# Hybrid transformer layer with four token mixers and a gated feed-forward

A Trainium2 kernel in Tile, and a series of changes to it. Each change is traced through the code, then its result is given.

The kernel normalises the input, projects it into nine groups, and runs four mixers (`dsa`, `pool`, `fox`, `ssd`) as Python generators whose instructions are interleaved with the weight matmuls. Weights stream in through `raw` tiles and are split into high and low float32r halves, so each product is three matmuls accumulated in PSUM. The mixer outputs are projected, normalised and added to the residual, and a gated feed-forward of 44 feature tiles follows, ending in a down projection over two row blocks of 128 tokens. Tagged tiles share a fixed number of slots, tracked reads and writes order the engines, and around the second normalisation the Vector and Scalar engines are held to program order.

## The inputs

The reference program's inputs, by name, type and shape:

~~~text
x: float32 [1, 256, 2048]
meta_tokens: float32 [16, 2048]
norm_mix_pre: float32 [1, 2048]
norm_mix_post: float32 [1, 2048]
norm_ffn_pre: float32 [1, 2048]
norm_ffn_post: float32 [1, 2048]
w_in: float32 [1, 2048, 4564]
ssd_conv_w: float32 [1, 4, 1024]
ssd_conv_b: float32 [1, 1024]
ssd_dt_bias: float32 [1, 8]
ssd_a_log: float32 [1, 8]
ssd_d: float32 [1, 8]
ssd_norm: float32 [1, 512]
pool_w: float32 [1, 4, 128, 128]
pool_scale: float32 [1, 512]
fox_f_bias: float32 [1, 8]
dsa_kv_norm: float32 [1, 128]
dsa_w_uk: float32 [1, 8, 128, 64]
dsa_w_uv: float32 [1, 8, 128, 64]
w_out: float32 [1, 2048, 2048]
ffn_w_gate: float32 [1, 2048, 5632]
ffn_w_up: float32 [1, 2048, 5632]
ffn_conv_w: float32 [1, 3, 5632]
ffn_conv_b: float32 [1, 5632]
ffn_w_down: float32 [1, 5632, 2048]
~~~

## The kernel

This version passes the check below. Parts that the changes do not touch are left out, as marked.

~~~python
from contextlib import ExitStack
import concourse.bass as bass
from concourse import mybir
from concourse._compat import with_exitstack
F32 = mybir.dt.float32
F32R = mybir.dt.float32r
AF = mybir.ActivationFunctionType
ALU = mybir.AluOpType
AX = mybir.AxisListType
P = 128
NMETA = 16
SEQ = 256
L = NMETA + SEQ
LQ = SEQ + 2
D = 2048
KT = D // P
FFN = 5632
FT = FFN // P
H = 8
HD = 64
EPS = 1e-6
TOPK = 64
STEPS = 2
PRE = 4
OUT_CUTS = ((0, 256), (256, 256), (512, 512), (1024, 512), (1536, 512))
AHEAD = (1, 3, 4)
WARM = (11, 7, 7)
PIECES = (4, 2, 2, 2)
LATER = 1
BIG = 1e30
NOT_ADMISSIBLE = -3.0e38
TAKEN = -3.39e38
TAKEN_LIMIT = -3.2e38
SEG = ((0, 16), (16, 128), (144, 128))
SEGQ = ((0, 2), (2, 128), (130, 128))
C_GPRE, C_GPOST, C_GFFN = 0, 16, 32
C_CONVW, C_CONVB = 48, 80
C_SSDN, C_POOLS, C_KVN, C_DSKIP = 88, 92, 96, 97
C_FCW, C_FCB = 101, 101 + 3 * FT
C_MASK15 = C_FCB + FT
C_PARITY, C_MASK01, C_OWN = C_MASK15 + 1, C_MASK15 + 3, C_MASK15 + 5
NCOL = C_OWN + 8
C_SELFOX, C_SELSSD, C_SELTOK = 2 * P, 3 * P, 4 * P
NCST = 5 * P
W_IN_GROUPS = {
# ... lines 46 to 55 left out
G_IDX, G_DQ, G_XS, G_BC, G_FK, G_FQ, G_FV, G_Z, G_POOL = W_IN_GROUPS
ORDER = ("idx", "dq", "fk", "fq", "xs", "fv", "bc", "z", "pool")
NG = len(ORDER)
NARROW = (G_DQ, G_FQ, G_Z)
MIX_ROWS = {"dsa": 12, "fox": 8, "ssd": 0, "pool": 4}
MIX_ORDER = ("dsa", "pool", "fox", "ssd")
def bcast(ap, dims):
    return bass.AP(tensor=ap.tensor, offset=ap.offset, ap=[ap.ap[0], *dims])
@with_exitstack
def hybrid_layer(ctx: ExitStack, tc, t):
    nc = tc.nc
    mm = nc.tensor.matmul
    act = nc.scalar.activation
    V = nc.vector
    G = nc.gpsimd
    const = ctx.enter_context(tc.tile_pool(name="const", bufs=1))
    wpool = ctx.enter_context(tc.tile_pool(name="wpool", bufs=1))
    dram = ctx.enter_context(tc.tile_pool(name="dram", bufs=1, space=bass.MemoryType.DRAM))
    pacc = ctx.enter_context(tc.tile_pool(name="pacc", bufs=4, space=bass.MemoryType.PSUM))
    pmix = ctx.enter_context(tc.tile_pool(name="pmix", bufs=4, space=bass.MemoryType.PSUM))
    pin = tc.keep_in_program_order
    def acc():
        return pacc.tile([P, 512], F32, tag="acc", name="acc")
    def mix_ps():
        return pmix.tile([P, 512], F32, tag="mx", name="mx")
    cols = const.tile([P, NCOL], F32, name="cols")
    rows = const.tile([P, 32], F32, name="rows")
    cst = const.tile([P, NCST], F32, name="cst")
    ident, upper = cst[:, 0:P], cst[:, P:2 * P]
    sel_fox, sel_ssd, sel_tok = (cst[0:16, c:c + P] for c in (C_SELFOX, C_SELSSD, C_SELTOK))
    ones = const.tile([P, P], F32, name="ones")
    V.memset(ones, 1.0)
    def col(c):
        return cols[:, c:c + 1]
    queue = []
# ... lines 91 to 94 left out
    NJ = FT // 4
# ... lines 96 to 101 left out
    def load(i):
        if i >= len(queue) or i in raws:
            return
        raws[i] = wpool.tile([P, 2048], F32, tag="raw", bufs=3, name="raw")
        n = PIECES[i] if i < 4 else 1
        for q in range(n):
            c = slice(2048 * q // n, 2048 * (q + 1) // n)
            if i < 3:
                k = slice(4 * q // n, 4 * (q + 1) // n)
                nc.sync.dma_start(xr[i][:, k, :], t["xT"][:, 4 * i + k.start:4 * i + k.stop, :])
            nc.sync.dma_start(raws[i][:, c], queue[i][:, c])
    def split_hi(i, half, n, pool=None):
        load(i)
        hi = (pool or wpool).tile([P, 1024], F32R, tag="whi", bufs=4, name="whi")
        lo = (pool or wpool).tile([P, 1024], F32R, tag="wlo", bufs=4, name="wlo")
        halves[i, half] = (hi, lo)
        steps = []
        for q in range(n):
            c = slice(1024 * q // n, 1024 * (q + 1) // n)
            src = raws[i][:, 1024 * half + c.start:1024 * half + c.stop]
            act(hi[:, c], src, AF.Copy)
            steps.append((lo[:, c], src, hi[:, c].bitcast(F32)))
        return iter(steps)
    def split_lo(steps, most=None):
        for _, (lo, src, hi) in zip(range(most or 16), steps):
            V.tensor_tensor(lo, src, hi, ALU.subtract)
    def split(i, half, pool=None):
        if i < len(queue):
            split_lo(split_hi(i, half, 2 if i == 0 else 1, pool))
# ... lines 131 to 147 left out
    def drain(name):
        while name not in finished:
            assert step(only=name) or step(), name
    state = {"next": 0}
    def tile_matmuls(accs, hi_lo, kts, n, feat, first, last, sub=None):
        i = state["next"]
        state["next"] += 1
        for half in range(2):
            if (i, half) not in halves:
                split(i, half)
        load(i + 1)
        load(i + 2)
        def pair(f, half, kk):
            hi, lo = halves[i, half]
            k = 2 * half + kk
            xh, xl = hi_lo(kts[k])
            c = slice(kk * 512 + f * P, kk * 512 + (f + 1) * P)
            st = first and k == 0
            en = last and k == 3
            mm(accs[f][:, :n], hi[:, c], xh, start=st, stop=False)
            mm(accs[f][:, :n], hi[:, c], xl, start=False, stop=False)
            mm(accs[f][:, :n], lo[:, c], xh, start=False, stop=en)
        for part in range(2):
            if (i + 1, part) not in halves:
                split(i + 1, part)
            if last:
                for f in (2 * part, 2 * part + 1):
                    for k in range(4):
                        pair(f, k // 2, k % 2)
            else:
                late = first and part == 0 and i > 0
                for f, kk in sorted(((f, kk) for f in range(4) for kk in range(2)),
                                    key=lambda c: (c[0] == 3, c[1], c[0]) if late else (c[1], c[0])):
                    pair(f, part, kk)
            step(STEPS)
        for half in range(2):
            del halves[i, half]
    def rstd_columns(small, sq, scale, segs, ps, meanwhile=None):
        n_seg, ng = len(segs), len(sq)
        order = [(g, j, i) for g in range(ng) for j in range(len(sq[g])) for i in (1, 2, 0)]
        for g, j, i in order:
            c0, n = segs[i]
            mm(ps[0:n, g * n_seg + i:g * n_seg + i + 1], sq[g][j][:, c0:c0 + n], ones[:, 0:1],
               start=(g, j, i) == order[0], stop=(j == len(sq[g]) - 1), skip_group_check=True)
        w = ng * n_seg
        v = small.tile([P, 4, 8], F32, tag="rs", bufs=2, name="rs")
        G.memset(v, 1.0)
        n0 = segs[0][1]
        pv = ps[:, 0:w].rearrange("p (g s) -> p g s", g=ng)
        vv = v[:, 0, 0:w].rearrange("p (g s) -> p g s", g=ng)
        V.tensor_scalar(vv[0:n0, :, 0:1], pv[0:n0, :, 0:1], scale, EPS, op0=ALU.mult, op1=ALU.add)
        V.tensor_scalar(vv[:, :, 1:n_seg], pv[:, :, 1:n_seg], scale, EPS, op0=ALU.mult, op1=ALU.add)
        rsqrt(v[:, 0, 0:w], v[:, 1, 0:w], v[:, 2, 0:w], v[:, 3, 0:w], meanwhile)
        return v[:, 2, 0:w]
    def rsqrt(v, s, y, z, meanwhile=None):
        pin(act(s, v, AF.Sqrt))
        if meanwhile:
            meanwhile()
        V.reciprocal(y, s)
        V.tensor_tensor(z, y, y, ALU.mult)
        V.scalar_tensor_tensor(z, z, -0.5, v, op0=ALU.mult, op1=ALU.mult)
        V.scalar_tensor_tensor(y, z, 1.5, y, op0=ALU.add, op1=ALU.mult)
    def rstd_spread(y, i, n, out):
        nc.tensor.transpose(out, y[0:n, i:i + 1].to_broadcast([n, P]), ident[0:n, 0:n])
    def rstd_rows(small, sq, scale, segs, out_rows):
        y = rstd_columns(small, sq, scale, segs, mix_ps())
        yield
        for g in range(len(sq)):
            ps2 = mix_ps()
            for i, (c0, n) in enumerate(segs):
                rstd_spread(y, g * len(segs) + i, n, ps2[:, c0:c0 + n])
            tot = segs[-1][0] + segs[-1][1]
            act(out_rows[g], ps2[:, 0:tot], AF.Copy)
    def run(gen):
        for _ in gen:
            pass
    mixers = ExitStack()
    M = mixers.enter_context(tc.tile_pool(name="mixers", bufs=1, side="left"))
    xst = ExitStack()
    X = xst.enter_context(tc.tile_pool(name="xsplit", bufs=1, side="right"))
    def q4(dt=F32, w=L, name="q4"):
        full = M.tile([P, 4, L], dt, tag="q4", bufs=10, name=name)
        if w == L:
            return full
        f = bcast(full, [[1, 4 * w]])
        return f.rearrange("p (a b) -> p a b", b=w)
    xh = X.tile([P, KT, L], F32R, name="xh")
    xl = X.tile([P, KT, L], F32R, name="xl")
    xr = [q4(name="xr") for _ in range(4)]
    nc.sync.dma_start(cols[:, 0:KT], t["cols"][:, 0:KT])
    root = const.tile([P, 1], F32, name="root")
    def root_table():
        pin(act(root, ones[:, 0:1], AF.Sqrt))
    root_table()
    def keep_warm(n):
        ps = mix_ps()
        for _ in range(n):
            mm(ps[:, 0:P], ones, ones, start=True, stop=True)
# ... lines 246 to 258 left out
    rstd = M.tile([P, L], F32, tag="rstd", name="rstd")
    sqs = M.tile([P, 4, L], F32, tag="q4", bufs=10, name="sqs")
    def stats():
        for c in range(4):
# ... lines 263 to 267 left out
            E = G if c < 3 else V
# ... lines 269 to 278 left out
    U = {}
    def project(g):
# ... lines 281 to 291 left out
        if g == G_IDX:
            c_raw = M.tile([P, L], F32, tag="s272", bufs=6, name="c_raw")
            qi = M.tile([P, 2, L], F32, tag="qi", name="qi")
            ki = M.tile([P, L], F32, tag="s272", bufs=6, name="ki")
            misc = M.tile([HD, L], F32, tag="s272", bufs=6, name="misc")
# ... lines 297 to 312 left out
    def mixed_out(name):
        mixed[name] = (q4(F32R, LQ, name="mh" + name), q4(F32R, LQ, name="ml" + name))
        return mixed[name]
    tok = {}
    drow = dram.tile([16, 400], F32, name="drow")
    def small_values():
        c_raw, qi, ki, misc = U[G_IDX]
        raw = M.tile([P, 3, 20], F32, tag="raw20", name="raw20")
# ... lines 321 to 328 left out
        w = M.tile([P, 8, 3, 16], F32, tag="sp", name="sp")
# ... lines 330 to 351 left out
        wi = M.tile([P, 3, 4], F32, tag="wi", name="wi")
# ... lines 353 to 366 left out
        cum = M.tile([P, 56], F32, tag="cum", name="cum")
# ... lines 368 to 376 left out
        rsb = M.tile([16, 400], F32, tag="rsb", name="rsb")
# ... lines 378 to 387 left out
        b0 = M.tile([P, 19], F32, tag="fb0", name="fb0")
# ... lines 389 to 394 left out
        a0 = M.tile([P, 2, 9], F32, tag="a0", name="a0")
# ... lines 396 to 398 left out
        e0 = M.tile([P, LQ], F32, tag="e0", name="e0")
# ... lines 400 to 403 left out
    def drow_ap(row, colm, dims):
        return bass.AP(tensor=drow.tensor, offset=drow.offset + row * 400 + colm, ap=dims)
    own = bcast(cols[:, C_OWN:C_OWN + 8], [[1, 8], [0, HD]])
    def heads(ap):
        return ap.rearrange("p (h d) -> p h d", d=HD)
    def repeat(src, n, name):
        dst = M.tile([P, n, P], F32, tag="relu", name="rep" + name)
        for f in range(n):
            G.tensor_copy(dst[:, f, :].rearrange("p (h t) -> p h t", t=16), bcast(src(f), [[0, H], [1, 16]]))
        return dst
    def block_diagonal(name):
        return M.tile([P, 512], F32, tag="blk", bufs=2, name="blk" + name)
    def attention(name, q, k, v, blk, bias):
        mh, ml = mixed_out(name)
        for qt, nk in ((1, 144), (2, 272)):
# ... lines 419 to 433 left out
            st = M.tile([P, 3, 8], F32, tag="st", bufs=2, name="st")
# ... lines 435 to 440 left out
            sm = M.tile([P, P], F32, tag="p0", bufs=2, name="sm")
# ... lines 442 to 444 left out
            p0 = M.tile([P, P], F32, tag="p0", bufs=2, name="p0")
            act(p0, ps[:, 0:P], AF.Copy)
            pts = []
            for kt in range(1, qt + 1):
                pt = M.tile([P, H, P], F32, tag="pt", bufs=2, name="pt")
# ... lines 450 to 463 left out
            o = M.tile([P, H, HD], F32, tag="o", bufs=2, name="o")
# ... lines 465 to 473 left out
        qb = M.tile([P, 4, 32], F32, tag="p0", bufs=2, name="qb")
# ... lines 475 to 480 left out
        s0 = M.tile([P, 24], F32, tag="s0", bufs=2, name="s0")
        b0 = bias(0)
        if b0 is None:
            V.tensor_scalar(s0[:, 0:16], ps[:, 0:16], 0.125, None, op0=ALU.mult)
        else:
            V.scalar_tensor_tensor(s0[:, 0:16], ps[:, 0:16], 0.125, b0, op0=ALU.mult, op1=ALU.add)
        V.tensor_reduce(s0[:, 16:17], s0[:, 0:16], axis=AX.X, op=ALU.max)
        V.tensor_scalar(s0[:, 17:18], s0[:, 16:17], -1.0, None, op0=ALU.mult)
        act(s0[:, 0:16], s0[:, 0:16], AF.Exp, bias=s0[:, 17:18], accum_out=s0[:, 18:19])
        V.reciprocal(s0[:, 19:20], s0[:, 18:19])
        V.tensor_scalar(s0[:, 0:16], s0[:, 0:16], s0[:, 19:20], None, op0=ALU.mult)
        yield
        ps = mix_ps()
        nc.tensor.transpose(ps[0:16, 0:P], s0[:, 0:16], ident)
        p0 = M.tile([P, P], F32, tag="p0", bufs=2, name="p0m")
        act(p0[0:16, :], ps[0:16, 0:P], AF.Copy)
        yield
        ps = mix_ps()
        for h in range(H):
            r = 32 * (h // 2) + 2 * (h % 2)
            mm(ps[HD * (h % 2):HD * (h % 2) + HD, 2 * (h // 2):2 * (h // 2) + 2], v[0:16, 0, HD * h:HD * h + HD],
               p0[0:16, r:r + 2], start=True, stop=True)
        pv = ps[:, 0:8].rearrange("p (a b) -> p a b", b=2)
        act(mh[:, :, 0:2], pv, AF.Copy)
        V.tensor_tensor(ml[:, :, 0:2], pv, mh[:, :, 0:2].bitcast(F32), ALU.subtract)
        done.add("mix_" + name)
    wuk = M.tile([P, 512], F32, tag="o", bufs=2, name="wuk")
    wuv = M.tile([P, 512], F32, tag="o", bufs=2, name="wuv")
    def dsa():
        c_raw, qi, ki, misc = U[G_IDX]
        sq = M.tile([P, L], F32, tag="s272", bufs=6, name="csq")
        act(sq, c_raw, AF.Square)
        cr = M.tile([P, L], F32, tag="s272", bufs=6, name="crstd")
        yield from rstd_rows(M, [[sq]], 1.0 / P, SEG, [cr])
        c = M.tile([P, L], F32, tag="s272", bufs=6, name="c")
        V.scalar_tensor_tensor(c, c_raw, col(C_KVN), cr, op0=ALU.mult, op1=ALU.mult)
        yield
        sel = {}
        for qt, nk in ((1, 144), (2, 272)):
            q0 = SEG[qt][0]
            nb = 2 if qt == 1 else 1
            sc = M.tile([P, nk], F32, tag=f"sel{qt}", name=f"sel{qt}")
            r = M.tile([P, 4, nk], F32, tag="relu", name="relu")
            for h0 in range(0, 4, 2 * nb):
                pair = [mix_ps() for _ in range(2)]
                for j in range(nb):
                    for e, ps in enumerate(pair):
                        rr = slice(HD * e, HD * e + HD)
                        mm(ps[:, j * nk:(j + 1) * nk], qi[rr, h0 // 2 + j, q0:q0 + P], ki[rr, 0:nk], start=True, stop=True)
                for e, ps in enumerate(pair):
                    act(r[:, h0 + e:h0 + 2 * nb:2, :], ps[:, 0:nb * nk].rearrange("p (a b) -> p a b", b=nk), AF.Relu)
            yield
            wi = tok["wi"]
            V.tensor_scalar(sc, r[:, 0, :], wi[:, qt, 0:1], 0.0, op0=ALU.mult, op1=ALU.add)
            for h in range(1, 4):
                V.scalar_tensor_tensor(sc, r[:, h, :], wi[:, qt, h:h + 1], sc, op0=ALU.mult, op1=ALU.add)
            V.memset(sc[0:HD, nk - HD:nk], NOT_ADMISSIBLE)
            yield
            m8 = M.tile([P, 8], F32, tag="m8", name="m8")
# ... lines 540 to 547 left out
        vp = M.tile([P, 3, 512], F32, tag="v", bufs=2, name="vp")
        for pr in range(4):
            ps = mix_ps()
            mm(ps[:, 0:L], wuk[:, pr * P:(pr + 1) * P], c, start=True, stop=True)
            act(kp[:, pr, :], ps[:, 0:L], AF.Copy)
            if pr % 2:
                yield
        crep = repeat(lambda f: c[:, 0:16], 1, "dsa")
        blk = block_diagonal("dsa")
        for i, (c0, n) in enumerate(SEG):
            ps = mix_ps()
            if i == 0:
                mm(ps, crep[:, 0, :], wuv, start=True, stop=True)
                V.tensor_tensor(heads(blk), heads(ps), own, ALU.mult)
            else:
                mm(ps, c[:, c0:c0 + n], wuv, start=True, stop=True)
            act(vp[0:n, i, :], ps[0:n, :], AF.Copy)
            yield
        yield G_DQ
        def bias(qt):
            if qt == 0:
                return None
            nk = 144 if qt == 1 else 272
            s = M.tile([P, H, nk], F32, tag=f"b{qt}", name=f"p{qt}")
            return s, lambda h0, nb: bcast(sel[qt], [[0, nb], [1, nk]])
        yield from attention("dsa", U[G_DQ], kp, vp, blk, bias)
    def conv_silu(u, first, name):
        out = q4(name=name)
        for f in range(4):
            w = C_CONVW + 4 * (first + f)
            V.tensor_scalar(out[:, f, :], u[:, f, :], col(w + 3), col(C_CONVB + first + f), op0=ALU.mult, op1=ALU.add)
            for s in (1, 2, 3):
                V.scalar_tensor_tensor(out[:, f, s:L], u[:, f, 0:L - s], col(w + 3 - s), out[:, f, s:L],
                                       op0=ALU.mult, op1=ALU.add)
            act(out[:, f, :], out[:, f, :], AF.Silu)
            yield
        U[name] = out
    def ssd():
        yield from conv_silu(U[G_XS], 0, "xs")
        xs = U["xs"]
        xdt = M.tile([P, 3, 512], F32, tag="v", bufs=2, name="xdt")
# ... lines 589 to 601 left out
        e1 = M.tile([P, H, SEQ], F32, tag="b2", name="e1")
        G.dma_start(e1, drow_ap(0, NMETA, [[0, P], [400, H], [1, SEQ]]))
        e2 = M.tile([P, H, P], F32, tag="b1", name="e2")
# ... lines 605 to 617 left out
        g0 = M.tile([P, LQ], F32, tag="g0", name="g0")
        gm = M.tile([P, 2, SEQ + P], F32, tag="relu", name="gm")
        brep = M.tile([P, 2, 64], F32, tag="p0", bufs=2, name="brep")
# ... lines 621 to 623 left out
        for g in range(2):
            mm(ps[64 * g:64 * g + 64, 0:LQ], brep[:, g, :], bcm[:, 2 + g, L - LQ:L],
               start=True, stop=True)
        act(g0[:, 2:LQ], ps[:, 2:LQ], AF.Copy)
        V.tensor_tensor(g0[:, 0:2], ps[:, 0:2], cols[:, C_MASK01:C_MASK01 + 2], ALU.mult)
        V.tensor_tensor(e0, e0, g0, ALU.mult)
        yield
        for g in range(2):
            ps = mix_ps()
            mm(ps[:, 0:SEQ], bcm[:, g, 16:144], bcm[:, 2 + g, 16:L], start=True, stop=True)
            mm(ps[:, SEQ:SEQ + P], bcm[:, g, 144:L], bcm[:, 2 + g, 144:L], start=True, stop=True)
            V.tensor_tensor(gm[:, g, 0:P], ps[:, 0:P], upper, ALU.mult)
            act(gm[:, g, P:SEQ], ps[:, P:SEQ], AF.Copy)
            V.tensor_tensor(gm[:, g, SEQ:], ps[:, SEQ:SEQ + P], upper, ALU.mult)
            yield
            ev = e1[:, 4 * g:4 * g + 4, :]
            V.tensor_tensor(ev, ev, bcast(gm[:, g, 0:SEQ], [[0, 4], [1, SEQ]]), ALU.mult)
            ev = e2[:, 4 * g:4 * g + 4, :]
            V.tensor_tensor(ev, ev, bcast(gm[:, g, SEQ:], [[0, 4], [1, P]]), ALU.mult)
            yield
        yt = q4(w=LQ, name="yt")
        for qt in (0, 1, 2):
            c0, n = SEGQ[qt]
            py = mix_ps()
            for h in range(H if qt else 0):
                hs = slice(HD * h, HD * h + HD)
                mm(py[:, hs], e1[:, h, (qt - 1) * P:qt * P], xdt[:, 1, hs], start=(h == 0), stop=False,
                   skip_group_check=True)
                if qt == 2:
                    mm(py[:, hs], e2[:, h, :], xdt[:, 2, hs], start=False, stop=False, skip_group_check=True)
            mm(py[0:n, :], e0[:, c0:c0 + n], blk, start=(qt == 0), stop=True, skip_group_check=True)
            y = M.tile([P, 512], F32, tag="o", bufs=2, name="y")
            act(y[0:n, :], py[0:n, :], AF.Copy)
            yield
            ps = mix_ps()
            for f in range(4):
                nc.tensor.transpose(ps[:, f * P:f * P + n], y[0:n, f * P:(f + 1) * P], ident[0:n, 0:n])
            for f in range(4):
                V.scalar_tensor_tensor(yt[:, f, c0:c0 + n], xs[:, f, L - LQ + c0:L - LQ + c0 + n], col(C_DSKIP + f),
                                       ps[:, f * P:f * P + n], op0=ALU.mult, op1=ALU.add)
            yield
        yield G_Z
        z = U[G_Z]
        sq = q4(w=LQ, name="gsq")
        for f in range(4):
            V.tensor_tensor(yt[:, f, :], yt[:, f, :], z[:, f, :], ALU.mult)
            act(sq[:, f, :], yt[:, f, :], AF.Square)
            if f % 2:
                (V if f > 1 else G).tensor_tensor(sq[:, f, :], sq[:, f - 1, :], sq[:, f, :], ALU.add)
        root_table()
        rb = [M.tile([P, LQ], F32, tag="rb", bufs=2, name="rb") for _ in range(2)]
        yield from rstd_rows(M, [[sq[:, 1, :]], [sq[:, 3, :]]], 1.0 / 256, SEGQ, rb)
        yield
        mh, ml = mixed_out("ssd")
        for f in range(4):
            V.scalar_tensor_tensor(yt[:, f, :], yt[:, f, :], col(C_SSDN + f), rb[f // 2], op0=ALU.mult, op1=ALU.mult)
            act(mh[:, f, :], yt[:, f, :], AF.Copy)
            V.tensor_tensor(ml[:, f, :], yt[:, f, :], mh[:, f, :].bitcast(F32), ALU.subtract)
        done.add("mix_ssd")
    def fox():
        bt = {}
        cum = tok["cum"]
        b1 = M.tile([P, H, 144], F32, tag="b1", name="fb1")
        G.dma_start(b1, drow_ap(8, 0, [[0, P], [400, H], [1, 144]]))
        b2 = M.tile([P, H, L], F32, tag="b2", name="fb2")
        G.dma_start(b2, drow_ap(8, 0, [[0, P], [400, H], [1, L]]))
        b0 = tok["b0"]
        yield
        for h in range(H):
            pin(V.tensor_scalar(b1[:, h, :], b1[:, h, :], -1.0, cum[:, 24 + h:25 + h], op0=ALU.mult, op1=ALU.add))
        G.affine_select(b1[:, :, 16:144], b1[:, :, 16:144], pattern=[[0, H], [-1, P]], compare_op=ALU.is_ge, fill=-BIG,
                        base=0, channel_multiplier=1)
        yield
        for h in range(H):
            pin(V.tensor_scalar(b2[:, h, :], b2[:, h, :], -1.0, cum[:, 40 + h:41 + h], op0=ALU.mult, op1=ALU.add))
        G.affine_select(b2[:, :, 144:L], b2[:, :, 144:L], pattern=[[0, H], [-1, P]], compare_op=ALU.is_ge, fill=-BIG,
                        base=0, channel_multiplier=1)
        yield G_FV
        vt = U[G_FV]
        v = M.tile([P, 3, 512], F32, tag="v", bufs=2, name="fv")
        vrep = repeat(lambda f: vt[:, f, 0:16], 4, "fox")
        blk = block_diagonal("fox")
        for i, (c0, n) in enumerate(SEG):
            ps = mix_ps()
            for f in range(4):
                nc.tensor.transpose(ps[:, f * P:(f + 1) * P], vt[:, f, c0:c0 + n] if i else vrep[:, f, :], ident)
            act(v[0:n, i, :], ps[0:n, :], AF.Copy)
            if i == 0:
                V.tensor_tensor(heads(blk), heads(ps), own, ALU.mult)
            yield
        def bias(qt):
            if qt == 0:
                return b0[:, 0:16]
            b = b1 if qt == 1 else b2
            return b, lambda h0, nb: b[:, h0:h0 + 2 * nb - 1:2, :]
        yield from attention("fox", U[G_FQ], U[G_FK], v, blk, bias)
    pw = M.tile([P, 4, P], F32, tag="pw", name="pw")
    def pool():
# ... lines 722 to 725 left out
        for g, win in enumerate((2, 4, 8, 16)):
            a = M.tile([P, 2, L], F32, tag="relu", name="ws")
# ... lines 728 to 749 left out
    def load_small():
        nc.sync.dma_start(wuk, t["w_uk"])
        nc.sync.dma_start(wuv, t["w_uv"])
        nc.sync.dma_start(pw, t["pool_w"])
    for g in ORDER:
        project(g)
# ... lines 756 to 766 left out
    T = tst.enter_context(tc.tile_pool(name="resid", bufs=1, side="right"))
    xT = T.tile([P, KT, LQ], F32, name="xT2")
    G.dma_start(xT, t["xT"][:, :, L - LQ:L])
    mo = T.tile([P, KT, LQ], F32, name="mo")
    ssum = T.tile([P, LQ], F32, name="ssum")
    def square_add(total, src, first):
        if first:
            act(total, src, AF.Square)
        else:
            sq = T.tile([P, LQ], F32, tag="tsq", bufs=2, name="tsq")
            act(sq, src, AF.Square)
            V.tensor_tensor(total, total, sq, ALU.add)
    for f4 in range(4):
        accs = [acc() for _ in range(4)]
        if f4 == 3:
            root_table()
        for m, name in enumerate(MIX_ORDER):
            drain(name)
            mh, ml = mixed[name]
            tile_matmuls(accs, lambda k: (mh[:, k, :], ml[:, k, :]), [0, 1, 2, 3], LQ, True, m == 0, m == 3)
        for f in range(4):
            k = 4 * f4 + f
            def weigh():
                V.tensor_scalar(mo[:, k, :], accs[f][:, :LQ], col(C_GPOST + k), None, op0=ALU.mult)
            if k == KT - 1:
                slast = T.tile([P, LQ], F32, tag="tsq", bufs=2, name="slast")
                act(slast, accs[f][:, :LQ], AF.Square)
                weigh()
            else:
                if f == 3:
                    weigh()
                square_add(ssum, accs[f][:, :LQ], k == 0)
                if f < 3:
                    weigh()
    strict = ctx.enter_context(ExitStack())
    strict.enter_context(tc.manual_schedule(engines={mybir.EngineType.DVE, mybir.EngineType.Activation}))
    mrstd = mix_ps()
    pieces = split_hi(state["next"] + 1, 0, 4)
    split_lo(pieces, 1)
    y = rstd_columns(T, [[ssum, slast]], 1.0 / D, SEGQ, mix_ps(), lambda: split_lo(pieces, 1))
    split_lo(pieces)
    keep_warm(WARM[1])
    for i, (c0, n) in enumerate(SEGQ):
        rstd_spread(y, i, n, mrstd[:, c0:c0 + n])
    keep_warm(WARM[2])
    mixers.close()
    F = ctx.enter_context(tc.tile_pool(name="ffn", bufs=1, side="left"))
    xtok = F.tile([P, 2, D], F32, name="xtok")
    yT = F.tile([P, FT, SEQ], F32, name="yT")
    rstd2 = F.tile([P, LQ], F32, name="rstd2")
    hst = ExitStack()
    HP = hst.enter_context(tc.tile_pool(name="ffn_in", bufs=1, side="left"))
    hh = HP.tile([P, KT, LQ], F32R, name="hh")
    hl = HP.tile([P, KT, LQ], F32R, name="hl")
    def new_x(k):
        V.tensor_tensor(mo[:, k, :], mo[:, k, :], mrstd[:, :LQ], ALU.mult)
        (V if k < 2 else G).tensor_tensor(xT[:, k, :], xT[:, k, :], mo[:, k, :], ALU.add)
    def new_h(k):
        act(hh[:, k, :], xT[:, k, :], AF.Copy, scale=col(C_GFFN + k))
        V.scalar_tensor_tensor(hl[:, k, :], xT[:, k, :], col(C_GFFN + k), hh[:, k, :].bitcast(F32),
                               op0=ALU.mult, op1=ALU.subtract)
    seen = set()
    def ordered(k0, k1):
        for k in range(k0, k1):
            for j in range(min(k + AHEAD[min(k, len(AHEAD) - 1)], KT - 1) + 1):
                if j not in seen:
                    seen.add(j)
                    new_x(j)
            new_h(k)
    ordered(0, PRE)
    def new_hs():
        for k in range(PRE, KT, 2):
            ordered(k, k + 2)
            yield
    gens.append(["new_h", new_hs(), None])
    def ffn_stats(gate):
        for k in range(KT):
            if k == 0:
                pin(act(ssum, xT[:, k, :], AF.Square))
            else:
                sq = T.tile([P, LQ], F32, tag="tsq", bufs=2, name="tsq")
                pin(act(sq, xT[:, k, :], AF.Square))
                pin((G if k % 2 else V).tensor_tensor(ssum, ssum, sq, ALU.add))
            if k % 4 == 3:
                yield
        y = rstd_columns(T, [[ssum]], 1.0 / D, SEGQ, gate[3][:, 264:272])
        yield
        for i, (c0, n) in enumerate(SEGQ):
            rstd_spread(y, i, n, gate[i][:, 264:264 + n])
            act(rstd2[:, c0:c0 + n], gate[i][:, 264:264 + n], AF.Copy)
    def residual():
        for i in range(2):
            c0 = SEGQ[i + 1][0]
            for k0 in range(0, KT, 4):
                ps = acc()
                for j in range(4):
                    nc.tensor.transpose(ps[:, j * P:(j + 1) * P], xT[:, k0 + j, c0:c0 + P], ident)
                act(xtok[:, i, k0 * P:(k0 + 4) * P], ps, AF.Copy)
                yield
    feats = lambda k: (hh[:, k, :], hl[:, k, :])
    feats2 = lambda k: (hh[:, k, 2:LQ], hl[:, k, 2:LQ])
    def finish(j, gate, up):
        for f in range(4):
            k = 4 * j + f
            gs = tmp.tile([P, LQ], F32, tag="gs", bufs=2, name="gs")
            cv = tmp.tile([P, SEQ], F32, tag="cv", bufs=2, name="cv")
            V.tensor_tensor(gs, gate[f][:, :LQ], rstd2, ALU.mult)
            w = C_FCW + 3 * k
            act(cv, gs[:, 2:LQ], AF.Identity, bias=col(C_FCB + k), scale=col(w + 2))
            V.scalar_tensor_tensor(cv, gs[:, 1:LQ - 1], col(w + 1), cv, op0=ALU.mult, op1=ALU.add)
            V.scalar_tensor_tensor(cv, gs[:, 0:SEQ], col(w), cv, op0=ALU.mult, op1=ALU.add)
            act(cv, cv, AF.Silu)
            us = tmp.tile([P, SEQ], F32, tag="us", bufs=2, name="us")
            V.tensor_tensor(us, up[f][:, :SEQ], rstd2[:, 2:LQ], ALU.mult)
            V.tensor_tensor(yT[:, k, :], us, cv, ALU.mult)
    LAST = 4
    def ysplit(k):
        yh = Y.tile([P, SEQ], F32R, tag="yh", bufs=LAST + 1, name="yh")
        yl = Y.tile([P, SEQ], F32R, tag="yl", bufs=LAST + 1, name="yl")
        act(yh, yT[:, k, :], AF.Copy)
        V.tensor_tensor(yl, yT[:, k, :], yh.bitcast(F32), ALU.subtract)
        return yh, yl
    tmp = F
    for j in range(NJ):
        gate = [acc() for _ in range(4)]
        for c in range(4):
            tile_matmuls(gate, feats, list(range(4 * c, 4 * c + 4)), LQ, True, c == 0, c == 3)
        if j == 0:
            drain("new_h")
            strict.close()
            gens.append(["ffn_stats", ffn_stats(gate), None])
        up = [mix_ps() for _ in range(4)]
        for c in range(4):
            tile_matmuls(up, feats2, list(range(4 * c, 4 * c + 4)), SEQ, True, c == 0, c == 3)
# ... lines 901 to 904 left out
        if j == NJ - 3:
            drain("residual")
            tst.close()
            Y = ctx.enter_context(tc.tile_pool(name="down_in", bufs=1, side="right"))
            gpost_row = Y.tile([P, D], F32, name="gpost_row")
            G.dma_start(gpost_row, bass.AP(tensor=t["rows"].tensor, offset=t["rows"].offset + 32, ap=[[0, P], [1, D]]))
            ys = {0: ysplit(0), 1: ysplit(1)}
    hst.close()
    E = ctx.enter_context(tc.tile_pool(name="down", bufs=1, side="right"))
    po = [[acc() for _ in range(4)], [mix_ps() for _ in range(4)]]
    def down(k, i, y):
        for half in range(2):
            hi, lo = halves[base + k, half]
            for q in range(2):
                o = po[i][2 * half + q]
                c = slice(512 * q, 512 * q + 512)
                yh, yl = (a[:, i * P:(i + 1) * P] for a in y)
                mm(o, yh, hi[:, c], start=(k == 0), stop=False)
                mm(o, yl, hi[:, c], start=False, stop=False)
                mm(o, yh, lo[:, c], start=False, stop=(k == FT - 1))
    base = state["next"]
    for k in range(FT):
        i = base + k
        for half in range(2):
            if (i, half) not in halves:
                split(i, half)
        load(i + 1)
        load(i + 2)
        if k + 2 < FT:
            ys[k + 2] = ysplit(k + 2)
        if k + 1 < FT:
            for half in range(2):
                split(i + 1, half, E if FT - LAST <= k + 1 < FT - 2 else None)
        if k < FT - LAST:
            for b in range(2):
                down(k, b, ys[k])
    for b in range(2):
        for k in range(FT - LAST, FT):
            down(k, b, ys[k])
    for b in range(2):
        st = E.tile([P, 11], F32, tag="fst", bufs=2, name="fst")
        V.memset(st, 0.0)
        yo = E.tile([P, D], F32, tag="yo", bufs=2, name="yo")
        def weigh(q):
            pin(V.tensor_tensor(yo[:, 512 * q:512 * q + 512], po[b][q], gpost_row[:, 512 * q:512 * q + 512], ALU.mult))
        mean = [EPS, st[:, 4:5], st[:, 5:6], st[:, 6:7], st[:, 7:8]]
        for q in range(4):
            junk = E.tile([P, 512], F32, tag="junk", bufs=2, name="junk")
            act(junk, po[b][q], AF.Square, accum_out=st[:, q:q + 1])
            if q < 3:
                weigh(q)
            pin((V.scalar_tensor_tensor if q else V.tensor_scalar)(
                mean[q + 1], st[:, q:q + 1], 1.0 / D, mean[q], op0=ALU.mult, op1=ALU.add))
        y = st[:, 9:10]
        rsqrt(mean[4], st[:, 8:9], y, st[:, 10:11], lambda: weigh(3))
        for q, (c0, n) in enumerate(OUT_CUTS):
            c = slice(c0, c0 + n)
            V.scalar_tensor_tensor(yo[:, c], yo[:, c], y, xtok[:, b, c], op0=ALU.mult, op1=ALU.add)
            (nc.scalar if q % 2 else nc.sync).dma_start(t["out"][b * P:(b + 1) * P, c], yo[:, c])
def layout(inputs):
    import numpy as np
    f = {k: np.asarray(v) for k, v in inputs.items()}
    a = {}
    h = np.concatenate([f["meta_tokens"], f["x"][0]], axis=0)
    a["xT"] = h.T.reshape(KT, P, L).transpose(1, 0, 2)
    def cols_of(v, n):
        return v.reshape(n, P).T
    cw = f["ssd_conv_w"][0]
    fw = f["ffn_conv_w"][0]
    i = np.arange(P)[:, None]
    mask15 = np.where(i % 2 == 0, -BIG, 0.0)
    a["cols"] = np.concatenate([
        cols_of(f["norm_mix_pre"][0], 16), cols_of(f["norm_mix_post"][0], 16), cols_of(f["norm_ffn_pre"][0], 16),
        cw.reshape(4, 8, P).transpose(2, 1, 0).reshape(P, 32), cols_of(f["ssd_conv_b"][0], 8),
        cols_of(f["ssd_norm"][0], 4), cols_of(f["pool_scale"][0], 4), f["dsa_kv_norm"][0][:, None],
        cols_of(np.repeat(f["ssd_d"][0], HD), 4),
        fw.reshape(3, FT, P).transpose(2, 1, 0).reshape(P, 3 * FT), cols_of(f["ffn_conv_b"][0], FT), mask15,
        i % 2 == np.array([0, 1]), i % 16 <= np.array([14, 15]), i // 16 == np.arange(H)], axis=1).astype(np.float32)
    a["rows"] = np.concatenate([f["ssd_dt_bias"][0], f["fox_f_bias"][0], f["ssd_a_log"][0], np.zeros(8, np.float32),
                                f["norm_ffn_post"][0]])[None]
    p = i.T
    head = np.where(p % 32 < 4, 8 + p // 32 * 2 + p % 32 // 2, -1)
    a["consts"] = np.concatenate([np.eye(P), i <= p, i == head, i == p // 16, i == p % 16], axis=1).astype(np.float32)
    def tiles(w):
        k, n = w.shape
        return w.reshape(k // 512, 4, P, n // 512, 512).transpose(3, 0, 2, 1, 4).reshape(-1, P, 2048)
    w_in = f["w_in"][0]
    parts = []
    for g in ORDER:
        for c, n in W_IN_GROUPS[g]:
            parts.append(np.zeros((D, n), np.float32) if c is None else w_in[:, c:c + n])
    a["w_in"] = tiles(np.concatenate(parts, axis=1))
    w_out = f["w_out"][0]
    a["w_out"] = tiles(np.concatenate([w_out[P * MIX_ROWS[m]:P * MIX_ROWS[m] + 512] for m in MIX_ORDER], axis=0))
    a["w_gate"] = tiles(f["ffn_w_gate"][0])
    a["w_up"] = tiles(f["ffn_w_up"][0])
    a["w_down"] = f["ffn_w_down"][0].reshape(FT, P, D)
    a["w_uk"] = f["dsa_w_uk"][0].transpose(1, 0, 2).reshape(P, 512)
    a["w_uv"] = f["dsa_w_uv"][0].transpose(1, 0, 2).reshape(P, 512)
    a["pool_w"] = f["pool_w"][0].transpose(1, 0, 2)
    return {k: np.ascontiguousarray(v) for k, v in a.items()}
def kernel(**inputs):
    import concourse.bacc as _bacc
    import concourse.tile as _tile
    from concourse.bass_utils import run_bass_kernel_spmd as _run
    arrays = layout(inputs)
    nc = _bacc.Bacc("TRN2", target_bir_lowering=False, num_devices=1)
    t = {n: nc.dram_tensor(n, a.shape, F32, kind="ExternalInput").ap() for n, a in arrays.items()}
    t["out"] = nc.dram_tensor("out_0_dram", (SEQ, D), F32, kind="ExternalOutput").ap()
    with _tile.TileContext(nc) as tc:
        hybrid_layer(tc, t)
    r = _run(nc, [arrays], core_ids=[0])
    return r.results[0]["out_0_dram"].reshape(1, SEQ, D)
~~~

## The check

Each version is built for the chip and then run in the instruction-level simulator with its race detector on. The run must end, and the outputs must be finite and agree with the reference within bounds. A version can fail by a data race (a PSUM bank conflict among them), a semaphore race, a deadlock, NaN or inf, wrong values, a read of memory that it has not written, or a refusal by the build. The simulator fills memory that was never written with NaN and refuses most reads of bytes that still belong to an earlier tile. Tile gives a tile its slot at its first write; tiles of one tag take their slots in the order in which the code first writes them, while other ready work may be reordered; a deadlock over slots is found when the kernel is built.

## Change 1, to the kernel above

~~~diff
--- before.py
+++ after.py
@@ -930,9 +930,8 @@
                 split(i, half)
         load(i + 1)
         load(i + 2)
-        if k + 2 < FT:
-            ys[k + 2] = ysplit(k + 2)
         if k + 1 < FT:
+            ys[k + 1] = ysplit(k + 1)
             for half in range(2):
                 split(i + 1, half, E if FT - LAST <= k + 1 < FT - 2 else None)
         if k < FT - LAST:
@@ -942,25 +941,20 @@
         for k in range(FT - LAST, FT):
             down(k, b, ys[k])
     for b in range(2):
-        st = E.tile([P, 11], F32, tag="fst", bufs=2, name="fst")
+        st = E.tile([P, 8], F32, tag="fst", bufs=2, name="fst")
         V.memset(st, 0.0)
         yo = E.tile([P, D], F32, tag="yo", bufs=2, name="yo")
-        def weigh(q):
-            pin(V.tensor_tensor(yo[:, 512 * q:512 * q + 512], po[b][q], gpost_row[:, 512 * q:512 * q + 512], ALU.mult))
-        mean = [EPS, st[:, 4:5], st[:, 5:6], st[:, 6:7], st[:, 7:8]]
         for q in range(4):
             junk = E.tile([P, 512], F32, tag="junk", bufs=2, name="junk")
             act(junk, po[b][q], AF.Square, accum_out=st[:, q:q + 1])
-            if q < 3:
-                weigh(q)
-            pin((V.scalar_tensor_tensor if q else V.tensor_scalar)(
-                mean[q + 1], st[:, q:q + 1], 1.0 / D, mean[q], op0=ALU.mult, op1=ALU.add))
-        y = st[:, 9:10]
-        rsqrt(mean[4], st[:, 8:9], y, st[:, 10:11], lambda: weigh(3))
-        for q, (c0, n) in enumerate(OUT_CUTS):
-            c = slice(c0, c0 + n)
-            V.scalar_tensor_tensor(yo[:, c], yo[:, c], y, xtok[:, b, c], op0=ALU.mult, op1=ALU.add)
-            (nc.scalar if q % 2 else nc.sync).dma_start(t["out"][b * P:(b + 1) * P, c], yo[:, c])
+            V.tensor_tensor(yo[:, 512 * q:512 * q + 512], po[b][q], gpost_row[:, 512 * q:512 * q + 512], ALU.mult)
+        V.tensor_reduce(st[:, 4:5], st[:, 0:4], axis=AX.X, op=ALU.add)
+        V.tensor_scalar(st[:, 4:5], st[:, 4:5], 1.0 / D, EPS, op0=ALU.mult, op1=ALU.add)
+        rsqrt(st[:, 4:5], st[:, 5:6], st[:, 6:7], st[:, 7:8])
+        for q in range(4):
+            c = slice(512 * q, 512 * q + 512)
+            V.scalar_tensor_tensor(yo[:, c], yo[:, c], st[:, 6:7], xtok[:, b, c], op0=ALU.mult, op1=ALU.add)
+            nc.sync.dma_start(t["out"][b * P:(b + 1) * P, c], yo[:, c])
 def layout(inputs):
     import numpy as np
     f = {k: np.asarray(v) for k, v in inputs.items()}
~~~

The change splits `yT` one step ahead in the down loop instead of two, and rewrites the tail with one `tensor_reduce` mean, a plain `rsqrt` and four equal output pieces. Two things are to be checked: whether the `yh` and `yl` slots cover every live `ys` entry, including `ys[1]` made twice, and whether the eight columns of `st` hold each value until its last read.

`FT` is 44 and `LAST` is 4, so `yh` and `yl` have five slots each. `ysplit(0)` and `ysplit(1)` run at `j == NJ - 3`, and at `k` = 0 `ysplit(1)` runs again and replaces the dictionary entry. The first copy of entry 1 is then read only by its own subtraction, so its slots come free without any matmul. Counting that copy, entry 4 follows the unused copy, whose slot comes free first, and entry 5 follows entry 0; from `k` = 5 on, entry `k + 1` is the sixth tile after entry `k - 4`'s predecessor and follows entry `k - 4` in its slot, whose last `down` stands in iteration `k - 4`. Entry 43 is made at `k` = 42 and follows entry 38. Entries 40 to 43 then hold four slots, and no later tile asks for one.

In the tail, columns 0 to 3 of `st` take `accum_out`, and column 4 takes their sum and then the scaled mean. `rsqrt` receives columns 4, 5, 6 and 7 as `v`, `s`, `y` and `z`, all distinct. It never writes `v`, and it finishes `y` in column 6. Four pieces of 512 read that column and cover all 2048 outputs.

Verdict: it passes the check.

Result: the version passed the check.

## Change 2, on top of change 1

~~~diff
--- before.py
+++ after.py
@@ -522,12 +522,11 @@
             sc = M.tile([P, nk], F32, tag=f"sel{qt}", name=f"sel{qt}")
             r = M.tile([P, 4, nk], F32, tag="relu", name="relu")
             for h0 in range(0, 4, 2 * nb):
-                pair = [mix_ps() for _ in range(2)]
-                for j in range(nb):
-                    for e, ps in enumerate(pair):
-                        rr = slice(HD * e, HD * e + HD)
+                for e in range(2):
+                    ps = mix_ps()
+                    rr = slice(HD * e, HD * e + HD)
+                    for j in range(nb):
                         mm(ps[:, j * nk:(j + 1) * nk], qi[rr, h0 // 2 + j, q0:q0 + P], ki[rr, 0:nk], start=True, stop=True)
-                for e, ps in enumerate(pair):
                     act(r[:, h0 + e:h0 + 2 * nb:2, :], ps[:, 0:nb * nk].rearrange("p (a b) -> p a b", b=nk), AF.Relu)
             yield
             wi = tok["wi"]
@@ -666,6 +665,7 @@
         z = U[G_Z]
         sq = q4(w=LQ, name="gsq")
         for f in range(4):
+            act(z[:, f, :], z[:, f, :], AF.Silu)
             V.tensor_tensor(yt[:, f, :], yt[:, f, :], z[:, f, :], ALU.mult)
             act(sq[:, f, :], yt[:, f, :], AF.Square)
             if f % 2:
@@ -930,8 +930,9 @@
                 split(i, half)
         load(i + 1)
         load(i + 2)
+        if k + 2 < FT:
+            ys[k + 2] = ysplit(k + 2)
         if k + 1 < FT:
-            ys[k + 1] = ysplit(k + 1)
             for half in range(2):
                 split(i + 1, half, E if FT - LAST <= k + 1 < FT - 2 else None)
         if k < FT - LAST:
~~~

The change fills and evacuates the `dsa` score tiles one at a time, applies `AF.Silu` to `z` inside `ssd`, and splits `yT` two steps ahead in the down loop. Two things are to be checked: whether `z` passes through Silu exactly once between its projection and the product with `yt`, and whether the five `yh` and `yl` slots hold every `ys` entry until its last `down`.

In the version it starts from, which is given as correct, `z = U[G_Z]` goes straight into `V.tensor_tensor(yt[:, f, :], yt[:, f, :], z[:, f, :], ALU.mult)`. So a value g in `U[G_Z]` is already the finished gate. The diff leaves the projection alone and puts `act(z[:, f, :], z[:, f, :], AF.Silu)` in front of the product for all four `f`. The factor becomes g·sigmoid(g), which scales g by 0.52 at g = 0.1 and by 0.88 at g = 2. `rstd_rows` normalises over 256 features and cancels only a common scale, so the ratio of two such features shifts by about 1.7. `mh` and `ml` carry this into the output projection.

In the down loop, entry `k + 2` follows entry `k - 3` in one of five slots, and the `down` of `k - 3` stands in iteration `k - 3`. Entry 43 follows entry 38, and entries 40 to 43 keep four slots, so this place holds. The `dsa` tiles keep their matmuls and destinations. The gate is activated once too often, and the output is wrong.

Verdict: it gives wrong values.

Result: the version gave wrong values.

~~~text
output 0 (1, 256, 2048): relative error 1.030e-01 (under 2e-2 is asked for); farthest at (0, 161, 902): 13.438956260681152 for 10.081392288208008
~~~

## Change 3, to the kernel above

~~~diff
--- before.py
+++ after.py
@@ -23,8 +23,8 @@
 STEPS = 2
 PRE = 4
 OUT_CUTS = ((0, 256), (256, 256), (512, 512), (1024, 512), (1536, 512))
-AHEAD = (1, 3, 4)
-WARM = (11, 7, 7)
+AHEAD = (1, 2, 4)
+WARM = (9, 2, 2)
 PIECES = (4, 2, 2, 2)
 LATER = 1
 BIG = 1e30
@@ -805,10 +805,6 @@
     split_lo(pieces, 1)
     y = rstd_columns(T, [[ssum, slast]], 1.0 / D, SEGQ, mix_ps(), lambda: split_lo(pieces, 1))
     split_lo(pieces)
-    keep_warm(WARM[1])
-    for i, (c0, n) in enumerate(SEGQ):
-        rstd_spread(y, i, n, mrstd[:, c0:c0 + n])
-    keep_warm(WARM[2])
     mixers.close()
     F = ctx.enter_context(tc.tile_pool(name="ffn", bufs=1, side="left"))
     xtok = F.tile([P, 2, D], F32, name="xtok")
@@ -818,6 +814,19 @@
     HP = hst.enter_context(tc.tile_pool(name="ffn_in", bufs=1, side="left"))
     hh = HP.tile([P, KT, LQ], F32R, name="hh")
     hl = HP.tile([P, KT, LQ], F32R, name="hl")
+    def turned(src, i, k0, ps):
+        for j in range(4):
+            nc.tensor.transpose(ps[:, j * P:(j + 1) * P], src[:, k0 + j, SEGQ[i + 1][0]:SEGQ[i + 1][0] + P], ident)
+        return xtok[:, i, k0 * P:(k0 + 4) * P], ps
+    def keep(dst, ps):
+        act(dst, ps, AF.Copy)
+    keep_warm(WARM[1])
+    for i in range(2):
+        keep(*turned(mo, i, 8, mix_ps()))
+    for i, (c0, n) in enumerate(SEGQ):
+        rstd_spread(y, i, n, mrstd[:, c0:c0 + n])
+    later = [turned(mo, i, 12, mix_ps()) for i in range(2)]
+    keep_warm(WARM[2])
     def new_x(k):
         V.tensor_tensor(mo[:, k, :], mo[:, k, :], mrstd[:, :LQ], ALU.mult)
         (V if k < 2 else G).tensor_tensor(xT[:, k, :], xT[:, k, :], mo[:, k, :], ALU.add)
@@ -855,14 +864,17 @@
             rstd_spread(y, i, n, gate[i][:, 264:264 + n])
             act(rstd2[:, c0:c0 + n], gate[i][:, 264:264 + n], AF.Copy)
     def residual():
+        x2 = bcast(mo, [[D // 2, 2], [1, D // 2]])
+        nc.sync.dma_start(x2, t["x_tok"])
         for i in range(2):
-            c0 = SEGQ[i + 1][0]
-            for k0 in range(0, KT, 4):
-                ps = acc()
-                for j in range(4):
-                    nc.tensor.transpose(ps[:, j * P:(j + 1) * P], xT[:, k0 + j, c0:c0 + P], ident)
-                act(xtok[:, i, k0 * P:(k0 + 4) * P], ps, AF.Copy)
-                yield
+            keep(*turned(xT, i, 0, acc()))
+            yield
+            keep(*turned(xT, i, 4, acc()))
+            yield
+        for i in range(2):
+            dst = xtok[:, i, D // 2:D]
+            V.scalar_tensor_tensor(dst, dst, y[:, i + 1:i + 2], x2[:, i, :], op0=ALU.mult, op1=ALU.add)
+            yield
     feats = lambda k: (hh[:, k, :], hl[:, k, :])
     feats2 = lambda k: (hh[:, k, 2:LQ], hl[:, k, 2:LQ])
     def finish(j, gate, up):
@@ -967,6 +979,7 @@
     a = {}
     h = np.concatenate([f["meta_tokens"], f["x"][0]], axis=0)
     a["xT"] = h.T.reshape(KT, P, L).transpose(1, 0, 2)
+    a["x_tok"] = f["x"][0].reshape(2, P, D).transpose(1, 0, 2)[:, :, D // 2:]
     def cols_of(v, n):
         return v.reshape(n, P).T
     cw = f["ssd_conv_w"][0]
~~~

The change builds the second half of `xtok` from transposed `mo`, scaled by `y` and added to a token-major load of `x`, and shortens the warm-up and look-ahead. Two things are to be checked: whether every `xtok` column that `residual` reads has been written by then, and whether `mo` is fully consumed by `turned` and `new_x` before `x2` overwrites it.

`xtok` is `[P, 2, D]`, and the diff removes the loop that filled all 2048 columns. In its place `turned(xT, i, 0, acc())` and `turned(xT, i, 4, acc())` go through `keep` into columns 0 to 1023, and `keep(*turned(mo, i, 8, mix_ps()))` fills 1024 to 1535. For `k0` = 12, `turned` only transposes into PSUM and returns a slice of `xtok` with the tile. The name `later` is new in this diff, and the diff uses it only to hold those pairs, so no copy reaches columns 1536 to 2047.

`residual` then runs `V.scalar_tensor_tensor(dst, dst, ...)` with `dst = xtok[:, i, D // 2:D]`, which reads 1024 to 2047. Half of that range is unwritten. `ffn` opens on the left side just after `mixers.close()` on the same side, so those bytes still belong to mixer tiles. A chip would add stale mixer data to the residual.

`x2` covers 2048 elements of `mo`, inside slices 0 to 7, since 8 × 258 is 2064. `ordered(0, PRE)` calls `new_x` for slices 0 to 7 before that, and `turned` reads slices 8 to 15, so the second place holds.

Verdict: it reads memory that it has not written, or goes out of bounds.

Result: the version read memory that it had not written, or went out of bounds.

~~~text
RuntimeError: Attempt to read data for sbuf tensor xtok_4352 (id: 414) accessed memory that's potentially conflicting with
  - gsq_3351 (line 229, id: 318)
~~~

## Change 4, to the kernel above

~~~diff
--- before.py
+++ after.py
@@ -23,8 +23,8 @@
 STEPS = 2
 PRE = 4
 OUT_CUTS = ((0, 256), (256, 256), (512, 512), (1024, 512), (1536, 512))
-AHEAD = (1, 3, 4)
-WARM = (11, 7, 7)
+AHEAD = (1, 2, 4)
+WARM = (9, 2, 2)
 PIECES = (4, 2, 2, 2)
 LATER = 1
 BIG = 1e30
@@ -805,10 +805,6 @@
     split_lo(pieces, 1)
     y = rstd_columns(T, [[ssum, slast]], 1.0 / D, SEGQ, mix_ps(), lambda: split_lo(pieces, 1))
     split_lo(pieces)
-    keep_warm(WARM[1])
-    for i, (c0, n) in enumerate(SEGQ):
-        rstd_spread(y, i, n, mrstd[:, c0:c0 + n])
-    keep_warm(WARM[2])
     mixers.close()
     F = ctx.enter_context(tc.tile_pool(name="ffn", bufs=1, side="left"))
     xtok = F.tile([P, 2, D], F32, name="xtok")
@@ -818,6 +814,19 @@
     HP = hst.enter_context(tc.tile_pool(name="ffn_in", bufs=1, side="left"))
     hh = HP.tile([P, KT, LQ], F32R, name="hh")
     hl = HP.tile([P, KT, LQ], F32R, name="hl")
+    def turned(src, i, k0, ps):
+        for j in range(4):
+            nc.tensor.transpose(ps[:, j * P:(j + 1) * P], src[:, k0 + j, SEGQ[i + 1][0]:SEGQ[i + 1][0] + P], ident)
+        return xtok[:, i, k0 * P:(k0 + 4) * P], ps
+    def keep(dst, ps):
+        act(dst, ps, AF.Copy)
+    keep_warm(WARM[1])
+    for i in range(2):
+        keep(*turned(mo, i, 8, mix_ps()))
+    for i, (c0, n) in enumerate(SEGQ):
+        rstd_spread(y, i, n, mrstd[:, c0:c0 + n])
+    later = [turned(mo, i, 12, mix_ps()) for i in range(2)]
+    keep_warm(WARM[2])
     def new_x(k):
         V.tensor_tensor(mo[:, k, :], mo[:, k, :], mrstd[:, :LQ], ALU.mult)
         (V if k < 2 else G).tensor_tensor(xT[:, k, :], xT[:, k, :], mo[:, k, :], ALU.add)
@@ -833,6 +842,8 @@
                     seen.add(j)
                     new_x(j)
             new_h(k)
+            if later and k >= 1:
+                keep(*later.pop(0))
     ordered(0, PRE)
     def new_hs():
         for k in range(PRE, KT, 2):
@@ -855,14 +866,17 @@
             rstd_spread(y, i, n, gate[i][:, 264:264 + n])
             act(rstd2[:, c0:c0 + n], gate[i][:, 264:264 + n], AF.Copy)
     def residual():
+        x2 = bcast(mo, [[D // 2, 2], [1, D // 2]])
+        nc.sync.dma_start(x2, t["x_tok"])
         for i in range(2):
-            c0 = SEGQ[i + 1][0]
-            for k0 in range(0, KT, 4):
-                ps = acc()
-                for j in range(4):
-                    nc.tensor.transpose(ps[:, j * P:(j + 1) * P], xT[:, k0 + j, c0:c0 + P], ident)
-                act(xtok[:, i, k0 * P:(k0 + 4) * P], ps, AF.Copy)
-                yield
+            keep(*turned(xT, i, 0, acc()))
+            yield
+            keep(*turned(xT, i, 4, acc()))
+            yield
+        for i in range(2):
+            dst = xtok[:, i, D // 2:D]
+            V.scalar_tensor_tensor(dst, dst, y[:, i + 1:i + 2], x2[:, i, :], op0=ALU.mult, op1=ALU.add)
+            yield
     feats = lambda k: (hh[:, k, :], hl[:, k, :])
     feats2 = lambda k: (hh[:, k, 2:LQ], hl[:, k, 2:LQ])
     def finish(j, gate, up):
@@ -967,6 +981,7 @@
     a = {}
     h = np.concatenate([f["meta_tokens"], f["x"][0]], axis=0)
     a["xT"] = h.T.reshape(KT, P, L).transpose(1, 0, 2)
+    a["x_tok"] = f["x"][0].reshape(2, P, D).transpose(1, 0, 2)[:, :, D // 2:]
     def cols_of(v, n):
         return v.reshape(n, P).T
     cw = f["ssd_conv_w"][0]
~~~

The change builds the second half of `xtok` from transposed `mo`, copying the `later` tiles out inside `ordered`, then scales by `y` and adds a token-major load of `x`. Two things are to be checked: whether the four `pmix` slots suffice while `mrstd` and `later` are held under `manual_schedule`, and whether `turned` reads `mo` before `new_x` scales it.

After the sums, the `mx` tiles are first written in this order: the `rstd_columns` tile, `keep_warm`'s tile, two `turned` tiles, `mrstd`, two `later` tiles, `keep_warm`'s second tile. The last four together fill the four slots. They need the first four back: one is freed by the Vector reads that make `y`, one has no reader, and two are freed by `keep`. In program order on the Scalar engine those two copies stand before `new_h(0)`, so they wait on nothing that needs `mrstd`. The `later` copies follow `new_h(1)` and `new_h(2)`, both inside `ordered(0, PRE)`. No circle forms.

The transposes of `mo` slices 8 to 15 are coded before the first `new_x` call, so the in-place scaling waits for them, and the copies hold unscaled values. All of `xtok` columns 1024 to 2047 is written. `residual` multiplies by `y`, still live there; `rs` has two slots, and `ffn_stats` takes the other. `x2` overlays 2048 elements, within slices 0 to 7 (8 × 258 = 2064), and with `AHEAD` (1, 2, 4) `ordered(0, PRE)` has coded `new_x(0)` to `new_x(7)`.

Verdict: it passes the check.

Result: the version passed the check.

## Change 5, on top of change 1

~~~diff
--- before.py
+++ after.py
@@ -930,8 +930,9 @@
                 split(i, half)
         load(i + 1)
         load(i + 2)
+        if k + 2 < FT:
+            ys[k + 2] = ysplit(k + 2)
         if k + 1 < FT:
-            ys[k + 1] = ysplit(k + 1)
             for half in range(2):
                 split(i + 1, half, E if FT - LAST <= k + 1 < FT - 2 else None)
         if k < FT - LAST:
~~~

The change makes the down loop split `yT` two steps ahead, as `ys[k + 2]`, instead of one. Two things are to be checked: whether the five `yh` and `yl` slots hold every `ys` entry until its last `down`, including the final `LAST` entries kept for both row blocks, and whether each `ys[k]` exists, split from the right slice of `yT`, before `down` reads it.

The tags `yh` and `yl` have `LAST + 1` = 5 slots, and `FT` is 44. Entries 0 and 1 are made at `j == NJ - 3`, and iteration `k` now makes entry `k + 2`, so every entry is made once and in index order. Entry `k + 2` needs the slot of entry `k - 3`, whose two `down` calls stand in iteration `k - 3`. Entry 43 is made at `k` = 41 and follows entry 38, read in iteration 38. Entry 39 is read in iteration 39. Entries 40 to 43 stay in four slots through the closing loops over `b`, and the guard `k + 2 < FT` asks for no further tile. The five slots suffice.

`ysplit(k)` reads `yT[:, k, :]`, and the result is stored under the same index, so `ys[k + 2] = ysplit(k + 2)` pairs slice and key. `down(k, b, ys[k])` uses `ys[0]` and `ys[1]` from the `j` loop and every other entry from iteration `k - 2`, earlier in the code. The matmuls then wait for the tracked writes of `yh` and `yl`. The weights `halves[base + k, half]` carry the same `k`, so each product meets its own rows.

Verdict: it passes the check.

Result: the version passed the check.
